# A change to a kernel

A Trainium2 kernel in Tile for eight cores. Each change is traced through the code before it is run; then its result is given, and at the end why.

## The inputs

From the reference program:

~~~python
D_MODEL = 1024
BATCH = 1
SEQ = 1024
DEPTH = 1
CHUNK = 128
PLE_DIM = 256
A_HEADS = 8
A_HEAD_DIM = 64
A_WIDTH = A_HEADS * A_HEAD_DIM
B_GROUPS = 4
B_GROUP_DIM = 128
B_WIDTH = B_GROUPS * B_GROUP_DIM
C_GROUPS = 8
C_GROUP_DIM = 64
C_WIDTH = C_GROUPS * C_GROUP_DIM
CONV_WIDTH = 31
N_BRANCHES = 3
LN_EPS = 1e-5
DEEPNORM_ALPHA = (2 * DEPTH) ** 0.25
DEEPNORM_BETA = (8 * DEPTH) ** -0.25
IN_SIZES = (A_WIDTH, A_WIDTH, A_WIDTH, B_WIDTH, B_WIDTH, C_WIDTH, C_WIDTH, C_WIDTH,
            N_BRANCHES * D_MODEL, D_MODEL)
IN_WIDTH = sum(IN_SIZES)
kernel_name = "hybrid_gmlp_fnet_conformer_deepnorm"
_first_inputs = setup_float32
_narrow_inputs = setup_float32
~~~

The reference program's inputs, by name, type and shape, before any split over the cores:

~~~text
x: bfloat16 [1, 1024, 1024]
p: bfloat16 [1, 1, 1024, 256]
w_in: bfloat16 [1, 1024, 8192]
b_in: bfloat16 [1, 8192]
a_ln_g: bfloat16 [1, 512]
a_ln_b: bfloat16 [1, 512]
a_ws: bfloat16 [1, 8, 128, 128]
a_bs: bfloat16 [1, 8, 128]
c_conv_w: bfloat16 [1, 31, 512]
c_conv_b: bfloat16 [1, 512]
c_ln_g: bfloat16 [1, 512]
c_ln_b: bfloat16 [1, 512]
w_pa: bfloat16 [1, 512, 1024]
w_pb: bfloat16 [1, 512, 1024]
w_pc: bfloat16 [1, 512, 1024]
w_out: bfloat16 [1, 1024, 1024]
b_out: bfloat16 [1, 1024]
w_ple: bfloat16 [1, 256, 1024]
ln_g: bfloat16 [1, 1024]
ln_b: bfloat16 [1, 1024]
~~~

## The kernel

This version passes the check below.

~~~python
import numpy as np
import ml_dtypes
from concourse import bass, mybir
from concourse.libnrt import PhysicalAddress, get_dma_mask_from_physical, logical_to_physical_core_id
BF = mybir.dt.bfloat16
F32 = mybir.dt.float32
AF = mybir.ActivationFunctionType
OP = mybir.AluOpType
EPS = 1e-5
ALPHA = 2.0 ** 0.25
GROUPS = [list(range(8))]
def input_shard_spec():
    c8 = ("core_a", "core_b", "hbm")
    return {
        "c_conv_w": (None, None, c8),
        "c_conv_b": (None, c8),
        "c_ln_g": (None, c8),
        "c_ln_b": (None, c8),
        "p": (None, None, ("core_a", "core_b"), None),
    }
def _dbg(nc, name, ap):
    pass
def _consts():
    bf = ml_dtypes.bfloat16
    k = np.zeros((128, 2048), np.float64)
    off = {}
    pos = 0
    def put(name, m):
        nonlocal pos
        k[: m.shape[0], pos : pos + m.shape[1]] = m
        off[name] = (pos, m.shape[0], m.shape[1])
        pos += m.shape[1]
    j = np.arange(128)
    row = 2 * (j % 64) + j // 64
    perm = np.zeros((128, 128))
    perm[row, j] = 1
    put("perm", perm)
    put("ident", np.eye(128))
    put("mask", np.tile(np.eye(64), (2, 1)))
    for ee in range(2):
        s = np.zeros((31, 34))
        for mi in range(34):
            t = 31 + ee - mi
            if 0 <= t < 31:
                s[t, mi] = 0.5
        put(f"tap{ee}", s)
    split = pos
    ang = 2 * np.pi * np.outer(j, j) / 128
    put("cs", np.concatenate([np.cos(ang), np.sin(ang)], 1) / np.sqrt(128))
    put("mean", np.kron(np.eye(2), np.full((64, 64), 1 / 64)))
    put("blk2", np.kron(np.eye(2), np.full((64, 1), 1 / 64)))
    put("ones", np.ones((1, 128)))
    dft = np.zeros((2, 128, 2306))
    m = np.arange(512).reshape(256, 2).T.reshape(512)
    cc, sc = np.cos(ang) / np.sqrt(128), np.sin(ang) / np.sqrt(128)
    for h in range(2):
        for ft in range(2):
            a = 2 * np.pi * (np.outer(128 * ft + row, 2 * m + h) % 1024) / 1024
            dft[h, :, 1024 * ft : 1024 * ft + 512] = np.cos(a) / 32
            dft[h, :, 1024 * ft + 512 : 1024 * ft + 1024] = -np.sin(a) / 32
        dft[h, :, 2048:2304] = np.concatenate([-sc, cc] if h else [cc, sc], 1)
        dft[h, :, 2304] = 1 - 2 * h
        dft[h, :, 2305] = 2 - 2 * h
    return k[:, :pos].astype(bf), off, split, dft.astype(bf)
def kernel(tc, ins, outs):
    nc = tc.nc
    kc, off, split, dftc = _consts()
    kc_d = nc.inline_tensor(kc, name="kconst")
    dft_d = nc.inline_tensor(dftc, name="dftconst")
    sel_d = nc.inline_tensor(np.kron(np.eye(8), np.ones((1, 64))).astype(ml_dtypes.bfloat16), name="selconst")
    x, w_in, b_in = ins["x"], ins["w_in"], ins["b_in"]
    recvU = nc.dram_tensor("recvU", [8 * 8192], BF, kind="Internal")
    recvC = nc.dram_tensor("recvC", [8 * 8192], BF, kind="Internal")
    pid = nc.sync.partition_id()
    g = pid // 2
    h = pid % 2
    pp = nc.gpsimd.partition_id()
    gp = pp // 2
    with tc.sbuf_pool(name="sb", bufs=1) as sb, tc.psum_pool(name="ps", bufs=8) as ps:
        ntile = [0]
        def T(shape, dt=BF, name=None, tag=None):
            ntile[0] += 1
            return sb.tile(shape, dt, name=name or f"t{ntile[0]}", **({"tag": tag} if tag else {}))
        def PS(shape=(128, 512), dt=F32):
            ntile[0] += 1
            return ps.tile(list(shape), dt, name=f"ps{ntile[0]}", tag="bank")
        kt_ = T([128, kc.shape[1] - split], name="kc")
        permt = T([128, split], name="permt")
        def K(name):
            o, r, w = off[name]
            if o < split:
                return permt[0:r, o : o + w]
            return kt_[0:r, o - split : o - split + w]
        warm = T([128, 1], F32, "warm")
        nc.vector.memset(warm[:], 0.0)
        nc.scalar.activation(warm[:], warm[:], AF.Gelu_apprx_tanh)
        hp = T([128, 528], name="hp")
        nc.vector.memset(hp[:], 0.0)
        mhalf = T([128, 8], F32, "mhalf")
        nc.vector.memset(mhalf[:], -0.5)
        wz = T([128, 512], name="wz")
        nc.vector.memset(wz[:], 0.0)
        wps_ = PS()
        for i in range(17):
            nc.tensor.matmul(wps_[:, 0:128], lhsT=wz[:, 0:128], rhs=wz[:, 0:128], start=(i == 0), stop=(i == 16))
        nc.tensor.matmul(wps_[:], lhsT=wz[:, 0:128], rhs=wz[:], start=True, stop=True)
        ld = nc.sync.dma_start
        sd = nc.gpsimd.dma_start
        b2 = b_in[0]
        b2v = b2.rearrange("(a b) -> a b", b=512)
        cw = T([31, 64], name="cw")
        sd(out=cw[:], in_=ins["c_conv_w"][0])
        bvB = T([128, 64], name="bvB")
        sd(out=bvB[:], in_=b2[bass.ds(pp * 64 + 512, 64)].unsqueeze(0).to_broadcast([128, 64]))
        brow = T([16, 2, 64], name="brow")
        for s in range(2):
            sd(out=brow[3 * s : 3 * s + 3, :, :],
               in_=b2v[5 * s : 5 * s + 3, bass.ds(pp * 64, 64)].unsqueeze(1).to_broadcast([3, 2, 64]))
        for i, nm in enumerate(("c_conv_b", "c_ln_g", "c_ln_b")):
            sd(out=brow[6 + i : 7 + i, :, :], in_=ins[nm][0:1, :].unsqueeze(1).to_broadcast([1, 2, 64]))
        sd(out=brow[9:11, :, :], in_=b2v[3:5, bass.ds(gp * 128, 128)].rearrange("a (e c) -> a e c", e=2))
        hp_ = pp % 2
        sgn = T([128, 2], name="sgn")
        sd(out=sgn[:], in_=dft_d[bass.ds(hp_, 1), :, 2304:2306].rearrange("a p n -> (a p) n"))
        mrow = T([12, 128], name="mrow")
        b3 = b2[4096:7168].rearrange("(i h t d) -> h i t d", i=3, h=2, t=4)
        for i in range(3):
            sd(out=mrow[4 * i : 4 * i + 4, :], in_=b3[bass.ds(hp_, 1), i].rearrange("a t d -> (a t) d"))
        plb = T([128, 512], name="plb")
        sd(out=plb[:], in_=b2[bass.ds(hp_ * 512 + 7168, 512)].unsqueeze(0).to_broadcast([128, 512]))
        abs_ = T([8, 128], name="abs")
        sd(out=abs_[:], in_=ins["a_bs"][0])
        selt = T([8, 512], name="selt")
        sd(out=selt[:], in_=sel_d[:, :])
        ld(out=permt[:], in_=kc_d[:, 0:split])
        xnt = [T([128, 2, 1024], name=f"xn{b}") for b in range(4)]
        xn = [xnt[b // 2][:, b % 2, :] for b in range(8)]
        rcv = [[xnt[2 * w + gr][:].rearrange("p a b -> p (a b)").rearrange("p (r c) -> p r c", r=4) for gr in range(2)] for w in range(2)]
        wv3 = w_in[0].rearrange("(kt k) n -> k kt n", k=128)
        segs = {}
        def seg(nm, o, stride):
            t = T([128, 8, stride], name=f"w_{nm}")
            ld(out=t[:], in_=wv3[:, :, bass.ds((pid if stride == 64 else g) * stride + o, stride)])
            segs[nm] = t
        after = {3: [("glu", 3072, 64), ("val", 2560, 64)], 5: [("v", 512, 64)], 7: [("u", 0, 64)]}
        for b in range(8):
            ld(out=xn[b], in_=x[0, 128 * b : 128 * b + 128, :])
            for a in after.get(b, ()):
                seg(*a)
        ld(out=kt_[:], in_=kc_d[:, split:])
        seg("bz", 1536, 128)
        seg("cg", 3584, 64)
        seg("ag", 1024, 64)
        dft = T([128, 2306], name="dft", tag="r8c")
        ld(out=dft[:], in_=dft_d[bass.ds(h, 1), :, :].rearrange("a p n -> (a p) n"))
        seg("bg", 2048, 128)
        wm = T([128, 8, 3, 512], name="wm")
        for i in range(3):
            ld(out=wm[:, :, i, :], in_=wv3[:, :, bass.ds(h * 512 + (4096 + 1024 * i), 512)])
        xT, banks, wconv, bias, sg = _front(tc, nc, T, PS, K, xn, segs, bvB, wps_, brow, cw, sgn)
        grecv = T([128, 12, 128], BF, "grecv")
        paW = T([128, 2, 512], BF, "paW")
        vn = T([128, 8, 64], name="vn")
        ybT = T([128, 8, 64], name="ybT")
        with tc.collective(replica_groups=GROUPS, sems=11,
                           shared_outs=[recvU[:], recvC[:], vn[:], ybT[:], grecv[:], paW[:], *[t[:] for t in xnt]]) as cc:
            _body(tc, nc, locals())
        orow = outs[0][0].rearrange("(r m w) (n c) -> w n m r c", r=8, w=2, n=2)
        for w in range(2):
            for gr in range(2):
                for n in range(2):
                    (ld if n or not w else nc.scalar.dma_start)(
                        out=orow[w, n, :, 4 * gr : 4 * gr + 4, :], in_=rcv[w][gr][64 * n : 64 * n + 64])
def _front(tc, nc, T, PS, K, xn, segs, bvB, vbank, brow, cw, sgn):
    V, PE, AC, PL = (_InOrder(tc, e) for e in (nc.vector, nc.tensor, nc.scalar, nc.gpsimd))
    mm = PE.matmul
    xT = T([128, 8, 8, 128], name="xT")
    banks = {nm: PS() for nm in ("glu", "val")}
    banks["v"] = vbank
    def proj(nm, half):
        p = banks[nm]
        for kt in range(8):
            for e in range(2):
                mm(p[64 * e : 64 * e + 64, 256 * half : 256 * half + 256], lhsT=segs[nm][:, kt, :],
                                 rhs=xT[:, kt, 4 * half : 4 * half + 4, 64 * e : 64 * e + 64],
                                 start=(kt == 0), stop=(kt == 7), tile_position=(0, 64 * e), skip_group_check=True)
    def projv(blocks):
        p = banks["v"]
        for s in blocks:
            for kt in range(8):
                mm(p[:, 64 * s : 64 * s + 64], lhsT=xT[:, kt, s, :], rhs=segs["v"][:, kt, :],
                                 start=False, stop=(kt == 7), skip_group_check=True)
    ident = K("ident")
    BGLU, BZ = 4, 9
    def conv_weights():
        wps = PS([128, 34])
        for e in range(2):
            mm(wps[64 * e : 64 * e + 64, :], lhsT=cw[:], rhs=K(f"tap{e}"), start=True, stop=True, tile_position=(0, 64 * e))
        wsh = T([128, 34], BF, "wsh")
        V.tensor_copy(wsh[:], wps[:])
        wconv = T([128, 17, 128], BF, "wconv")
        PL.tensor_tensor(wconv[:].rearrange("p d (e c) -> p (d e) c", e=2), K("mask").unsqueeze(1).to_broadcast([128, 34, 64]),
                         wsh[:].unsqueeze(2).to_broadcast([128, 34, 64]), OP.mult)
        return wconv
    def biases():
        bps = PS([128, 48], BF)
        PE.transpose(bps[:, 0:11], brow[0:11].rearrange("r e c -> r (e c)"), ident[0:11, 0:11])
        bias = T([128, 16], F32, "bias")
        V.tensor_copy(bias[:, 0:11], bps[:, 0:11])
        sg = T([128, 4], F32, "sg")
        V.tensor_copy(sg[:, 0:2], sgn[:])
        V.tensor_scalar(sg[:, 2:3], bias[:, BZ : BZ + 1], sg[:, 1:2], None, OP.mult)
        V.tensor_scalar(sg[:, 3:4], bias[:, BGLU : BGLU + 1], 0.5, None, OP.mult)
        return bias, sg
    for b in range(8):
        tp = PS([128, 8, 128], BF)
        for kt in range(8):
            PE.transpose(tp[:, kt, :], xn[b][:, 128 * kt : 128 * kt + 128], K("perm"))
        V.tensor_copy(xT[:, 0:5, b, :], tp[:, 0:5, :])
        AC.copy(xT[:, 5:8, b, :], tp[:, 5:8, :])
        if b == 0:
            wconv = conv_weights()
        if b == 3:
            V.tensor_copy(banks["v"][:].rearrange("p (s d) -> p s d", s=8), bvB[:].unsqueeze(1).to_broadcast([128, 8, 64]))
        if b == 3:
            proj("glu", 0)
            proj("val", 0)
        if b == 5:
            projv(range(2))
            bias, sg = biases()
    projv(range(2, 6))
    proj("glu", 1)
    proj("val", 1)
    projv(range(6, 8))
    return xT, banks, wconv, bias, sg
def _body(tc, nc, L):
    hp, mhalf = L["hp"], L["mhalf"]
    (T, PS, K, xn, segs, brow, bvrow, cw, dft, wm, mrow, plb, abs_, selt, grecv, paW, xnt, rcv, xT, h, ld, wv3, b2) = (
        L[n] for n in "T PS K xn segs brow bvB cw dft wm mrow plb abs_ selt grecv paW xnt rcv xT h ld wv3 b2".split())
    recvU, recvC, vn, ybT, cc, ins, pid = (L[n] for n in "recvU recvC vn ybT cc ins pid".split())
    x = ins["x"]
    ident, perm, ones = K("ident"), K("perm"), K("ones")
    V, PE, AC, PL = (_InOrder(tc, e) for e in (nc.vector, nc.tensor, nc.scalar, nc.gpsimd))
    mm = PE.matmul
    ld = _InOrder(tc, nc.sync).dma_start
    wp = {}
    def load_wp(nm, parts=(0, 1)):
        if parts[0] == 0:
            wp[nm] = T([128, 4, 2, 512], BF, nm, "r8c" if nm == "w_pa" else None)
        for i in parts:
            ld(out=wp[nm][:, :, i, :],
               in_=ins[nm][0].rearrange("(kt k) n -> k kt n", k=128)[:, :, bass.ds((512 - h * 512) if i else h * 512, 512)])
    BU, BG_, BVAL, BGLU, BCG, BCONV, BLG, BLB, BZ, BBG = 0, 2, 3, 4, 5, 6, 7, 8, 9, 10
    mb = T([128, 12], F32, "mb")
    wconv, bias, sg = L["wconv"], L["bias"], L["sg"]
    def bcol(i):
        return bias[:, i : i + 1]
    def proj64(nm):
        p = PS()
        for kt in range(8):
            for e in range(2):
                mm(p[64 * e : 64 * e + 64, :], lhsT=segs[nm][:, kt, :], rhs=xT[:, kt, :, 64 * e : 64 * e + 64],
                   start=(kt == 0), stop=(kt == 7), tile_position=(0, 64 * e))
        return p
    p_glu = L["banks"]["glu"]
    tgl = T([128, 512], BF, "tgl", "s1kb")
    AC.activation(tgl[:], p_glu[:], AF.Tanh, bias=sg[:, 3:4], scale=0.5)
    tgl1 = T([128, 512], BF, "tgl1", "s1k")
    V.tensor_scalar(tgl1[:], tgl[:], 1.0, None, OP.add)
    p_val = L["banks"]["val"]
    V.scalar_tensor_tensor(hp[:, 8:520], p_val[:], bcol(BVAL), tgl1[:], OP.add, OP.mult)
    p_v = L["banks"]["v"]
    vs = T([128, 8, 64], name="vs")
    AC.activation(vs[:].rearrange("p s d -> p (s d)"), p_v[:], AF.Gelu_apprx_tanh)
    pl = PL.dma_start
    pp, hp_ = L["pp"], L["hp_"]
    wple = T([128, 2, 512], BF, "wple")
    pl(out=wple[:], in_=ins["w_ple"][0].rearrange("(kt k) n -> k kt n", k=128)[:, :, bass.ds(hp_ * 512, 512)])
    ws = T([128, 8, 128], BF, "ws")
    pl(out=ws[:].rearrange("p a k -> p (a k)"), in_=ins["a_ws"][0].rearrange("h (q a) k -> (h q) (a k)", a=8))
    pn = T([128, 2, 256], BF, "pn")
    pl(out=pn[:, 0, :], in_=ins["p"][0, 0, bass.ds(hp_ * 128, 128), :])
    pl(out=pn[:, 1, :], in_=ins["p"][0, 0, bass.ds(128 - hp_ * 128, 128), :])
    xpm = T([128, 8, 4, 128], name="xpm", tag="r8a")
    for kt in range(0, 8, 2):
        tmpx = T([128, 2, 4, 128], BF, "tmpx", "tmpx")
        V.tensor_scalar(tmpx[:], xT[:, kt : kt + 2, 4:8, :], sg[:, 0:1], None, OP.mult)
        V.tensor_tensor(xpm[:, kt : kt + 2], xT[:, kt : kt + 2, 0:4, :], tmpx[:], OP.add)
    p_c = PS()
    for d in range(17):
        mm(p_c[:], lhsT=wconv[:, 16 - d], rhs=hp[:, d : d + 512], start=(d == 0), stop=(d == 16))
    hc = T([128, 512], BF, "hc", "s1kb")
    AC.activation(hc[:], p_c[:], AF.Identity, bias=bcol(BCONV))
    p_u = proj64("u")
    us = T([128, 512], name="us")
    AC.activation(us[:], p_u[:], AF.Gelu_apprx_tanh, bias=bcol(BU))
    p_m = PS()
    mm(p_m[:], lhsT=K("mean"), rhs=hc[:], start=True, stop=True)
    dd = T([128, 512], name="dd")
    V.tensor_tensor(dd[:], hc[:], p_m[:], OP.subtract)
    sq = T([128, 512], name="sq")
    V.tensor_tensor(sq[:], dd[:], dd[:], OP.mult)
    p_z = PS()
    for kt in range(8):
        mm(p_z[:], lhsT=segs["bz"][:, kt, :], rhs=xpm[:, kt].rearrange("k f q -> k (f q)"), start=(kt == 0), stop=(kt == 7))
    zT = T([128, 512], name="zT")
    AC.activation(zT[:], p_z[:], AF.Identity, bias=sg[:, 2:3])
    p_var = PS([128, 8])
    for m in range(4):
        mm(p_var[:, 2 * m : 2 * m + 2], lhsT=sq[:, 128 * m : 128 * m + 128], rhs=K("blk2"), start=True, stop=True, skip_group_check=True)
    ve = T([128, 8], F32, "ve")
    V.tensor_scalar(ve[:], p_var[:], EPS, None, OP.add)
    pv = nc.vector.partition_id()
    hv = pv % 2
    xpar = T([128, 8, 512], name="xpar")
    for kt in range(0, 8, 4):
        V.tensor_copy(xpar[:, kt : kt + 4].rearrange("k kt (s j) -> k (kt s) j", s=8),
                      xT[:, kt : kt + 4].rearrange("k kt s j -> k (kt s) j")[:, :, bass.ds(hv * 64, 64)])
    rs = T([128, 8], F32, "rs")
    rsi = PL.tensor_tensor(rs[:], ve[:], mhalf[:], OP.pow)
    with tc.issue_after(rsi.ins):
        cc.remote_dma_broadcast_einops(vn[:], vs[:], remote_sem=cc.sems[1], rearrange="R (e m) S d -> S (m e) R d", sizes={"e": 2})
    lnv = T([128, 2, 512], BF, "lnv")
    pl(out=lnv[:, 0, :], in_=ins["a_ln_g"][0:1, :].to_broadcast([128, 512]))
    pl(out=lnv[:, 1, :], in_=ins["a_ln_b"][0:1, :].to_broadcast([128, 512]))
    xo = T([128, 2, 512], BF, "xo")
    xrow = x[0].rearrange("(s m w) (n c) -> s n m w c", s=8, w=2, n=2)
    for n in range(2):
        pl(out=xo[64 * n : 64 * n + 64], in_=xrow[bass.ds(pp, 1), n].rearrange("a m w c -> (a m) w c"))
    vecs = T([128, 3, 512], BF, "vecs")
    for i, nm in enumerate(("b_out", "ln_g", "ln_b")):
        for n in range(2):
            pl(out=vecs[64 * n : 64 * n + 64, i, :], in_=ins[nm][0:1, 512 * n : 512 * n + 512].to_broadcast([64, 512]))
    rsb = T([128, 8, 64], name="rsb")
    V.tensor_copy(rsb[:], rs[:].unsqueeze(2).to_broadcast([128, 8, 64]))
    p_cg = proj64("cg")
    cgs = T([128, 512], name="cgs")
    AC.activation(cgs[:], p_cg[:], AF.Silu, bias=bcol(BCG))
    p_pq = [PS(), PS()]
    for i, tab in enumerate((K("cs"), dft[:, 2048:2304])):
        for f in range(2):
            mm(p_pq[i][:, 256 * f : 256 * f + 256], lhsT=zT[:, 128 * (2 * i + f) : 128 * (2 * i + f) + 128], rhs=tab, start=True, stop=True, skip_group_check=True)
    pqB = T([128, 512], BF, "pqB")
    AC.copy(pqB[:], p_pq[1][:])
    pq = T([128, 2, 512], name="pq")
    V.tensor_tensor(pq[:, 0, :], p_pq[0][:], pqB[:], OP.add)
    V.tensor_tensor(pq[:, 1, :], p_pq[0][:], pqB[:], OP.subtract)
    p_r = PS()
    for m in range(4):
        mm(p_r[:, 128 * m : 128 * m + 128], lhsT=rsb[:, 2 * m : 2 * m + 2, :].rearrange("p a b -> p (a b)"), rhs=ident, start=True, stop=True, skip_group_check=True)
    nd = T([128, 512], BF, "nd", "s1k")
    V.tensor_tensor(nd[:], dd[:], p_r[:], OP.mult)
    sc = T([128, 512], name="sc")
    AC.activation(sc[:], nd[:], AF.Silu, bias=bcol(BLB), scale=bcol(BLG))
    yc = T([128, 512], name="yc")
    V.tensor_tensor(yc[:], sc[:],
                    cgs[:], OP.mult)
    xp2 = T([128, 8, 2, 2, 64], name="xp2")
    xTk = xT[:].rearrange("k kt s j -> k kt (s j)")
    pq_ = (pv // 2) * 2 + (1 - hv)
    for w in range(2):
        V.tensor_copy(xp2[:, :, w, 0, :], xTk[:, :, bass.ds(pv * 128 + 64 * w, 64)])
        V.tensor_copy(xp2[:, :, w, 1, :], xTk[:, :, bass.ds(pq_ * 128 + 64 * w, 64)])
    p_ag = proj64("ag")
    ags = T([128, 512], name="ags")
    AC.activation(ags[:], p_ag[:], AF.Silu, bias=bcol(BG_))
    ug = T([128, 512], name="ug")
    V.tensor_tensor(ug[:], us[:],
                    ags[:], OP.mult)
    p_y = PS()
    for mp in range(2):
        for f in range(2):
            for t in range(2):
                mm(p_y[:, 256 * mp : 256 * mp + 256], lhsT=pq[:, mp, 256 * f + 128 * t : 256 * f + 128 * t + 128],
                   rhs=dft[:, 1024 * f + 512 * t + 256 * mp : 1024 * f + 512 * t + 256 * mp + 256],
                   start=(f == 0 and t == 0), stop=(f == 1 and t == 1), skip_group_check=True)
    p_bg = PS()
    for kt in range(8):
        mm(p_bg[:], lhsT=segs["bg"][:, kt, :], rhs=xpar[:, kt, :], start=(kt == 0), stop=(kt == 7))
    bgs = T([128, 512], name="bgs")
    AC.activation(bgs[:], p_bg[:], AF.Silu, bias=bcol(BBG))
    yb = T([128, 512], name="yb")
    V.tensor_tensor(yb[:].rearrange("p (mi mp) -> p mp mi", mp=2), p_y[:].rearrange("p (mp mi) -> p mp mi", mp=2),
                    bgs[:].rearrange("p (mi mp) -> p mp mi", mp=2), OP.mult)
    blocks = "R (e d) S m -> S (R d e m)"
    ycf, ugf, ybf = (t[:].rearrange("p (s m) -> p s m", s=8) for t in (yc, ug, yb))
    rC, rU = (t[:].rearrange("(i r d j) -> r d i j", i=4, r=2, d=64) for t in (recvC, recvU))
    ugT = T([128, 4, 128], name="ugT")
    ycT = T([128, 4, 128], name="ycT")
    cc.remote_dma_broadcast_einops(recvC[:], ycf, remote_sem=cc.sems[0], rearrange=blocks, sizes={"e": 2})
    cc.remote_dma_broadcast_einops(recvU[:], ugf, remote_sem=cc.sems[10], rearrange=blocks, sizes={"e": 2})
    cc.remote_dma_broadcast_einops(ybT[:], ybf, remote_sem=cc.sems[2], rearrange="R f S j -> S f R j")
    cc.wait_inc(cc.sems[1], 16, acquire=[vn[:]])
    cc.wait_inc(cc.sems[0], 16, acquire=[recvC[:]])
    cc.wait_inc(cc.sems[10], 16, acquire=[recvU[:]])
    cc.wait_inc(cc.sems[2], 16, acquire=[ybT[:]])
    wpl = T([128, 8, 512], BF, "wpl", "r8a")
    ld(out=wpl[:], in_=wv3[:, :, bass.ds(h * 512 + 7168, 512)])
    load_wp("w_pc")
    for r in range(2):
        ld(out=ycT[64 * r : 64 * r + 64], in_=rC[r])
        ld(out=ugT[64 * r : 64 * r + 64], in_=rU[r])
    load_wp("w_pb")
    load_wp("w_pa")
    _dbg(nc, "yc", ycf)
    _dbg(nc, "yb", ybf)
    _dbg(nc, "ug", ugf)
    _dbg(nc, "vs", vs[:])
    V.tensor_copy(p_bg[:], plb[:])
    V.tensor_copy(p_ag[:], plb[:])
    pairm = T([128, 128], F32, "pairm")
    one_eps = T([1, 130], F32, "one_eps")
    V.memset(one_eps[:, 0:128], 1.0)
    V.memset(one_eps[:, 128:129], 0.0)
    V.memset(one_eps[:, 129:130], EPS)
    V.tensor_scalar(pairm[:].rearrange("p (n m) -> p n m", n=2), K("mask").unsqueeze(1).to_broadcast([128, 2, 64]), 1 / 1024, None, OP.mult)
    wsT = T([128, 8, 128], BF, "wsT")
    pw = PS([128, 8, 128], BF)
    for hh in range(8):
        PE.transpose(pw[:, hh, :], ws[:, hh, :], ident)
    for e in range(2):
        V.tensor_copy(wsT[:].rearrange("k h (e q a) -> k e h q a", e=2, a=4)[:, e],
                      pw[:].rearrange("k (a e) (h q) -> k e h q a", e=2, h=8)[:, e])
    bps2 = PS([128, 16], BF)
    PE.transpose(bps2[:, 0:12], mrow[:], ident[0:12, 0:12])
    V.tensor_scalar(mb[:], bps2[:, 0:12], 0.5, None, OP.mult)
    gt = T([128, 12, 128], name="gt")
    gsend = T([128, 12, 128], name="gsend")
    res = T([128, 2, 512], F32, "res")
    for w in range(2):
        V.scalar_tensor_tensor(res[:, w, :], xo[:, w, :], ALPHA, vecs[:, 0, :], OP.mult, OP.add)
    pt = PS([128, 2, 2, 128], BF)
    for s in range(2):
        for i in range(2):
            PE.transpose(pt[:, s, i, :], pn[:, s, 128 * i : 128 * i + 128], perm)
    pT = T([128, 2, 2, 2, 64], name="pT")
    for w in range(2):
        for s in range(2):
            V.tensor_scalar(pT[:, w, :, s, :], pt[:, s, :, 64 * w : 64 * w + 64], 0.5, None, OP.mult)
    for grp in range(6):
        p = PS()
        for i in range(2):
            t = 2 * grp + i
            for kt in range(8):
                mm(p[:, 256 * i : 256 * i + 256], lhsT=wm[:, kt, t // 4, 128 * (t % 4) : 128 * (t % 4) + 128],
                   rhs=xp2[:, kt].rearrange("k w s m -> k (w s m)"), start=(kt == 0), stop=(kt == 7), skip_group_check=True)
        for i in range(2):
            t = 2 * grp + i
            pw_ = p[:, 256 * i : 256 * i + 256].rearrange("p (w s m) -> p s w m", w=2, s=2)
            AC.activation(gt[:, t, :].rearrange("p (w m) -> p w m", w=2), pw_[:, 0], AF.Tanh, bias=mb[:, t : t + 1], scale=0.5)
            last_gate = AC.activation(gsend[:, t, :].rearrange("p (w m) -> p w m", w=2), pw_[:, 1], AF.Tanh, bias=mb[:, t : t + 1], scale=0.5)
    vf = vn[:].rearrange("p r d -> p (r d)")
    st = T([128, 6], F32, "st")
    V.bn_stats(st[:], vf)
    ag2 = T([128, 2], F32, "ag2")
    V.bn_aggr(ag2[:], st[:])
    v1 = T([128, 1], F32, "v1")
    V.tensor_scalar(v1[:], ag2[:, 1:2], EPS, None, OP.add)
    rv = T([128, 1], F32, "rv")
    rvi = PL.tensor_tensor(rv[:], v1[:], mhalf[:, 0:1], OP.pow)
    va = T([128, 512], BF, "va", "s1k")
    V.tensor_scalar(va[:], vf, ag2[:, 0:1], rv[:], OP.subtract, OP.mult)
    V.tensor_tensor(va[:], va[:], lnv[:, 0, :], OP.mult)
    V.tensor_tensor(va[:], va[:], lnv[:, 1, :], OP.add)
    with tc.issue_after(rvi.ins):
        for tgt, arm in _arms(tc, 1):
            cc.remote_dma(grecv[:], gsend[:], remote_sem=cc.sems[3], **tgt)
    tpl = T([128, 512], name="tpl")
    psend = T([128, 2, 512], name="psend")
    def ple(w):
        p = (p_bg, p_ag)[w]
        for kt in range(8):
            mm(p[:], lhsT=xp2[:, kt, w].rearrange("k s m -> k (s m)"), rhs=wpl[:, kt, :], start=False, stop=(kt == 7), skip_group_check=True)
        act = AC.activation(tpl[:], p[:], AF.Tanh, scale=0.5)
        p2 = PS()
        for kt in range(2):
            mm(p2[:], lhsT=pT[:, w, kt].rearrange("p s m -> p (s m)"), rhs=wple[:, kt, :], start=(kt == 0), stop=(kt == 1))
        return act, V.scalar_tensor_tensor(psend[:, w, :], tpl[:], 1.0, p2[:], OP.add, OP.mult)
    def ple_send(w):
        for tgt, arm in _arms(tc, 1):
            par = arm.logical % 2
            dst = paW[64 * par : 64 * par + 64, w, :]
            cc.remote_dma(dst, psend[64:128, w, :], remote_sem=cc.sems[4 + w], **tgt)
            nc.gpsimd.dma_start(out=dst, in_=psend[0:64, w, :])
    first_ple, _ = ple(0)
    with tc.issue_after(rvi.ins):
        ple_send(0)
    cc.wait_inc(cc.sems[3], NENG, acquire=[grecv[:]])
    cc.wait_inc(cc.sems[4], NENG, acquire=[paW[:, 0, :]])
    wo = T([128, 8, 1024], BF, "wo")
    wos = ins["w_out"][0].rearrange("(hh kt k) n -> k hh kt n", k=128, hh=2)
    for i, hh in enumerate((h, 1 - h)):
        d = ld(out=wo[:, 4 * i : 4 * i + 4, :], in_=wos[:, bass.ds(hh, 1)].rearrange("k a kt n -> k (a kt) n"))
        if i:
            tc.add_manual_dep(d.ins, first_ple.ins.name, mybir.DependencyInfo(mybir.DependencyClass.Sync, mybir.DependencyReason.DATA))
    yaT = T([128, 4, 128], name="yaT")
    p_x = PS()
    absj = abs_[:].rearrange("h (m e) -> h e m", e=2)
    for i in range(4):
        mm(p_x[:, 128 * i : 128 * i + 128], lhsT=selt[:, 128 * i : 128 * i + 128], rhs=absj, start=True, stop=False, skip_group_check=True)
        for r in range(2):
            hd = 2 * i + r
            mm(p_x[64 * r : 64 * r + 64, 128 * i : 128 * i + 128], lhsT=va[:, 64 * hd : 64 * hd + 64], rhs=wsT[:, hd, :],
               start=False, stop=True, tile_position=(0, 64 * r), skip_group_check=True)
    V.tensor_tensor(yaT[:].rearrange("p i j -> p (i j)"), p_x[:], ugT[:].rearrange("p i j -> p (i j)"), OP.mult)
    PL.tensor_tensor(res[:, 0, :], paW[:, 0, :], res[:, 0, :], OP.add)
    mg = T([128, 8, 128], name="mg")
    moving = {
        "w_pc": lambda kt, w: ycT[:, kt, 64 * w : 64 * w + 64],
        "w_pb": lambda kt, w: ybT[:, 2 * kt + w, :],
        "w_pa": lambda kt, w: yaT[:, kt, 64 * w : 64 * w + 64],
    }
    def merged(w, *halves):
        for hf in halves or (0, 1):
            msl = mg[:, 4 * hf : 4 * hf + 4, 64 * w : 64 * w + 64]
            for bi, (nm, gi) in enumerate((("w_pc", 2), ("w_pb", 1), ("w_pa", 0))):
                p = PS([128, 4, 64])
                for i in range(4):
                    for kt in range(4):
                        mm(p[:, i, :], lhsT=wp[nm][:, kt, hf, 128 * i : 128 * i + 128], rhs=moving[nm](kt, w),
                           start=(kt == 0), stop=(kt == 3), skip_group_check=True)
                gsl = (gt, grecv)[hf][:, 4 * gi : 4 * gi + 4, 64 * w : 64 * w + 64]
                if bi == 0:
                    V.scalar_tensor_tensor(msl, gsl, 1.0, p[:], OP.add, OP.mult)
                else:
                    tm = T([128, 4, 64], BF, name=f"tm{w}{hf}{bi}", tag=f"tm{bi}")
                    V.scalar_tensor_tensor(tm[:], gsl, 1.0, p[:], OP.add, OP.mult)
                    V.tensor_tensor(msl, msl, tm[:], OP.add)
    def out_mm(w):
        bank = PS()
        for kt in range(8):
            for n in range(2):
                mm(bank[64 * n : 64 * n + 64, :], lhsT=mg[:, kt, 64 * w : 64 * w + 64], rhs=wo[:, kt, 512 * n : 512 * n + 512],
                   start=(kt == 0), stop=(kt == 7), tile_position=(0, 64 * n))
        return bank
    def stats(w, bank):
        fin = T([128, 512], F32, f"fin{w}")
        acc = T([128, 2], F32, f"acc{w}")
        V.scalar_tensor_tensor(fin[:], bank[:], 0.5, res[:, w, :], OP.mult, OP.add, accum_out=acc[:, 0:1])
        AC.activation(tpl[:], fin[:], AF.Square, accum_out=acc[:, 1:2])
        return fin, acc
    def pair_mean(acc):
        p_s = PS([128, 2])
        mm(p_s[:], lhsT=one_eps[:, 0:128], rhs=one_eps[:, 128:130], start=True, stop=False)
        mm(p_s[:], lhsT=pairm[:], rhs=acc[:], start=False, stop=True)
        return p_s
    def rstd(w, p_s):
        mv = T([128, 2], F32, f"mv{w}")
        V.tensor_scalar(mv[:, 0:1], p_s[:, 0:1], -1.0, None, OP.mult)
        V.scalar_tensor_tensor(mv[:, 1:2], mv[:, 0:1], mv[:, 0:1], p_s[:, 1:2], OP.mult, OP.subtract, reverse1=True)
        return mv, PL.tensor_tensor(mv[:, 1:2], mv[:, 1:2], mhalf[:, 0:1], OP.pow)
    def send_out(w, after):
        with tc.issue_after(after.ins):
            for tgt, arm in _arms(tc, None):
                r = arm.logical % 8
                inbound = tgt.pop("inbound")
                if r:
                    cc.remote_dma(rcv[w][r // 4][:, r % 4, :], rcv[w][0][:, 0, :], remote_sem=cc.sems[6 + 2 * w + r // 4], **tgt)
                else:
                    for gr, lo in ((0, 1), (1, 0)):
                        cc.wait_inc(cc.sems[6 + 2 * w + gr], sum(inbound[4 * gr + lo : 4 * gr + 4]), acquire=[rcv[w][gr][:, lo:4, :]])
    merged(0)
    ple(1)
    bank0 = out_mm(0)
    fin0, acc0 = stats(0, bank0)
    with tc.issue_after(rvi.ins):
        ple_send(1)
    cc.wait_inc(cc.sems[5], NENG, acquire=[paW[:, 1, :]])
    resi = PL.tensor_tensor(res[:, 1, :], paW[:, 1, :], res[:, 1, :], OP.add)
    merged(1, 0)
    mv0, _ = rstd(0, pair_mean(acc0))
    nb0 = T([128, 1], F32, "nb0")
    nb0i = PL.tensor_tensor(nb0[:], mv0[:, 0:1], mv0[:, 1:2], OP.mult)
    n0 = T([128, 512], BF, "n0")
    AC.activation(n0[:], fin0[:], AF.Identity, bias=nb0[:], scale=mv0[:, 1:2])
    merged(1, 1)
    V.tensor_tensor(n0[:], n0[:], vecs[:, 1, :], OP.mult)
    V.tensor_tensor(rcv[0][0][:, 0, :], n0[:], vecs[:, 2, :], OP.add)
    send_out(0, nb0i)
    bank1 = out_mm(1)
    fin1, acc1 = stats(1, bank1)
    mv1, pow1 = rstd(1, pair_mean(acc1))
    V.scalar_tensor_tensor(fin1[:], fin1[:], mv1[:, 0:1], vecs[:, 1, :], OP.add, OP.mult)
    V.scalar_tensor_tensor(rcv[1][0][:, 0, :], fin1[:], mv1[:, 1:2], vecs[:, 2, :], OP.mult, OP.add)
    send_out(1, pow1)
NENG = 16
class _InOrder:
    def __init__(self, tc, engine):
        self.tc, self.engine, self.last = tc, engine, None
    def __getattr__(self, name):
        call = getattr(self.engine, name)
        def traced(*args, **kwargs):
            ins = self.tc.keep_in_program_order(call(*args, **kwargs))
            if self.last is not None:
                self.tc.add_manual_dep(ins.ins, self.last, mybir.DependencyInfo(mybir.DependencyClass.NoSync, mybir.DependencyReason.DATA))
            self.last = ins.ins.name
            return ins
        return traced
def _arms(tc, xor):
    for arm in tc.SwitchCoreId([mybir.EngineType.Pool], n=128):
        r = arm.logical % 8
        phys = [logical_to_physical_core_id(arm.logical - r + i, node_id_4=arm.node_id_4, trn_type="TRN2") for i in range(8)]
        to = 0 if xor is None else r ^ xor
        pa = PhysicalAddress.from_phys(phys[to], node_id=arm.node_id_4)
        tgt = dict(pid=pa.pnc, routing_id=pa.rid, dma_engine_mask=get_dma_mask_from_physical(arm.pa.phys, phys[to]))
        if xor is None:
            tgt["inbound"] = [get_dma_mask_from_physical(s, phys[0]).bit_count() for s in phys]
        else:
            assert tgt["dma_engine_mask"].bit_count() == NENG
        yield tgt, arm
~~~

## The check

Each version is built for the chip and then run in the instruction-level simulator with its race detector on. The run must end, and the outputs must be finite and agree with the reference within bounds. A version can fail by a data race, a semaphore race, a deadlock, NaN or inf, wrong values, a read of memory that it has not written, or a refusal by the build. The simulator fills memory that was never written with NaN and refuses most reads of bytes that still belong to an earlier tile. Tile gives a tile its slot at its first write; tiles of one tag take their slots in the order in which the code first writes them, while other ready work may be reordered; a deadlock over slots is found when the kernel is built. The race detector takes semaphore waits and drains, with what follows from them, as order. Queue order serves between TensorE's matmuls and transposes, except in the row-tile case below; on another engine it does not order a compute instruction's write after an earlier compute instruction's read, whatever the distance. It also counts as data races, when nothing orders them, two engines on one PSUM bank and 32-partition quadrant, reads included; two matmuls from different row tiles of one tiling mode into one bank and quadrant; and two Pool instructions in which different Q7 cores both read or both write the same 16 partitions, the cores being counted from each operand's start partition. A wait on an engine's compute instruction covers its earlier compute instructions. Most reads of SBUF or PSUM bytes last written under another tensor's name are refused, padding included.

## Change 1, to the kernel above

~~~diff
--- before.py
+++ after.py
@@ -104,66 +104,84 @@
         for i in range(17):
             nc.tensor.matmul(wps_[:, 0:128], lhsT=wz[:, 0:128], rhs=wz[:, 0:128], start=(i == 0), stop=(i == 16))
         nc.tensor.matmul(wps_[:], lhsT=wz[:, 0:128], rhs=wz[:], start=True, stop=True)
-        ld = nc.sync.dma_start
-        sd = nc.gpsimd.dma_start
-        b2 = b_in[0]
-        b2v = b2.rearrange("(a b) -> a b", b=512)
-        cw = T([31, 64], name="cw")
-        sd(out=cw[:], in_=ins["c_conv_w"][0])
-        bvB = T([128, 64], name="bvB")
-        sd(out=bvB[:], in_=b2[bass.ds(pp * 64 + 512, 64)].unsqueeze(0).to_broadcast([128, 64]))
-        brow = T([16, 2, 64], name="brow")
-        for s in range(2):
-            sd(out=brow[3 * s : 3 * s + 3, :, :],
-               in_=b2v[5 * s : 5 * s + 3, bass.ds(pp * 64, 64)].unsqueeze(1).to_broadcast([3, 2, 64]))
-        for i, nm in enumerate(("c_conv_b", "c_ln_g", "c_ln_b")):
-            sd(out=brow[6 + i : 7 + i, :, :], in_=ins[nm][0:1, :].unsqueeze(1).to_broadcast([1, 2, 64]))
-        sd(out=brow[9:11, :, :], in_=b2v[3:5, bass.ds(gp * 128, 128)].rearrange("a (e c) -> a e c", e=2))
-        hp_ = pp % 2
-        sgn = T([128, 2], name="sgn")
-        sd(out=sgn[:], in_=dft_d[bass.ds(hp_, 1), :, 2304:2306].rearrange("a p n -> (a p) n"))
-        mrow = T([12, 128], name="mrow")
-        b3 = b2[4096:7168].rearrange("(i h t d) -> h i t d", i=3, h=2, t=4)
-        for i in range(3):
-            sd(out=mrow[4 * i : 4 * i + 4, :], in_=b3[bass.ds(hp_, 1), i].rearrange("a t d -> (a t) d"))
-        plb = T([128, 512], name="plb")
-        sd(out=plb[:], in_=b2[bass.ds(hp_ * 512 + 7168, 512)].unsqueeze(0).to_broadcast([128, 512]))
-        abs_ = T([8, 128], name="abs")
-        sd(out=abs_[:], in_=ins["a_bs"][0])
-        selt = T([8, 512], name="selt")
-        sd(out=selt[:], in_=sel_d[:, :])
-        ld(out=permt[:], in_=kc_d[:, 0:split])
-        xnt = [T([128, 2, 1024], name=f"xn{b}") for b in range(4)]
-        xn = [xnt[b // 2][:, b % 2, :] for b in range(8)]
-        rcv = [[xnt[2 * w + gr][:].rearrange("p a b -> p (a b)").rearrange("p (r c) -> p r c", r=4) for gr in range(2)] for w in range(2)]
-        wv3 = w_in[0].rearrange("(kt k) n -> k kt n", k=128)
-        segs = {}
-        def seg(nm, o, stride):
-            t = T([128, 8, stride], name=f"w_{nm}")
-            ld(out=t[:], in_=wv3[:, :, bass.ds((pid if stride == 64 else g) * stride + o, stride)])
-            segs[nm] = t
-        after = {3: [("glu", 3072, 64), ("val", 2560, 64)], 5: [("v", 512, 64)], 7: [("u", 0, 64)]}
-        for b in range(8):
-            ld(out=xn[b], in_=x[0, 128 * b : 128 * b + 128, :])
-            for a in after.get(b, ()):
-                seg(*a)
-        ld(out=kt_[:], in_=kc_d[:, split:])
-        seg("bz", 1536, 128)
-        seg("cg", 3584, 64)
-        seg("ag", 1024, 64)
-        dft = T([128, 2306], name="dft", tag="r8c")
-        ld(out=dft[:], in_=dft_d[bass.ds(h, 1), :, :].rearrange("a p n -> (a p) n"))
-        seg("bg", 2048, 128)
-        wm = T([128, 8, 3, 512], name="wm")
-        for i in range(3):
-            ld(out=wm[:, :, i, :], in_=wv3[:, :, bass.ds(h * 512 + (4096 + 1024 * i), 512)])
-        xT, banks, wconv, bias, sg = _front(tc, nc, T, PS, K, xn, segs, bvB, wps_, brow, cw, sgn)
+        xT = T([128, 8, 8, 128], name="xT")
+        xnt = [T([128, 2048], name=f"land{b}") for b in range(4)]
+        for t in xnt:
+            nc.vector.memset(t[:], 0.0)
+        rcv = [[xnt[2 * w + gr][:].rearrange("p (r c) -> p r c", r=4) for gr in range(2)] for w in range(2)]
         grecv = T([128, 12, 128], BF, "grecv")
         paW = T([128, 2, 512], BF, "paW")
         vn = T([128, 8, 64], name="vn")
         ybT = T([128, 8, 64], name="ybT")
-        with tc.collective(replica_groups=GROUPS, sems=11,
-                           shared_outs=[recvU[:], recvC[:], vn[:], ybT[:], grecv[:], paW[:], *[t[:] for t in xnt]]) as cc:
+        with tc.collective(replica_groups=GROUPS, sems=11 + len(CHUNKS),
+                           shared_outs=[xT[:], recvU[:], recvC[:], vn[:], ybT[:], grecv[:], paW[:], *[t[:] for t in xnt]]) as cc:
+            ld = _InOrder(tc, nc.sync).dma_start
+            sd = _InOrder(tc, nc.gpsimd).dma_start
+            ld(out=permt[:, 0:128], in_=kc_d[:, 0:128])
+            xown = T([128, 1024], name="xown", tag="r2a")
+            for i in range(2):
+                ld(out=xown[:, 512 * i : 512 * i + 512], in_=x[0, bass.ds(pid * 128, 128), 512 * i : 512 * i + 512])
+            wv3 = w_in[0].rearrange("(kt k) n -> k kt n", k=128)
+            segs = {}
+            def seg(nm, o, stride):
+                t = T([128, 8, stride], name=f"w_{nm}")
+                segs[nm] = t
+                return ld(out=t[:], in_=wv3[:, :, bass.ds((pid if stride == 64 else g) * stride + o, stride)])
+            for a in (("glu", 3072, 64), ("val", 2560, 64), ("u", 0, 64), ("v", 512, 64)):
+                seg(*a)
+            ld(out=permt[:, 128:split], in_=kc_d[:, 128:split])
+            b2 = b_in[0]
+            b2v = b2.rearrange("(a b) -> a b", b=512)
+            cw = T([31, 64], name="cw")
+            sd(out=cw[:], in_=ins["c_conv_w"][0])
+            bvB = T([128, 64], name="bvB")
+            sd(out=bvB[:], in_=b2[bass.ds(pp * 64 + 512, 64)].unsqueeze(0).to_broadcast([128, 64]))
+            brow = T([16, 2, 64], name="brow")
+            for s in range(2):
+                last = sd(out=brow[3 * s : 3 * s + 3, :, :],
+                          in_=b2v[5 * s : 5 * s + 3, bass.ds(pp * 64, 64)].unsqueeze(1).to_broadcast([3, 2, 64]))
+            hp_ = pp % 2
+            V, PE, AC = (_InOrder(tc, e) for e in (nc.vector, nc.tensor, nc.scalar))
+            tp = PS([128, 8, 128], BF)
+            for kt in range(8):
+                PE.transpose(tp[:, kt, :], xown[:, 128 * kt : 128 * kt + 128], K("perm"))
+            xl = T([128, 8, 128], name="xl", tag="r2b")
+            for i, (lo, hi) in enumerate(CHUNKS):
+                (AC.copy if i == 2 else V.tensor_copy)(xl[:, lo:hi, :], tp[:, lo:hi, :])
+            with tc.issue_after(last.ins):
+                for i, (lo, hi) in enumerate(CHUNKS):
+                    sent = cc.remote_dma_broadcast_einops(xT[:, lo:hi], xl[:, lo:hi], remote_sem=cc.sems[11 + i], repeat="R p k j -> S p k R j")
+            mark = T([1, 1], F32, "mark")
+            marked = _InOrder(tc, nc.gpsimd).memset(mark[:], 0.0)
+            for i, (lo, hi) in enumerate(CHUNKS):
+                cc.wait_inc(cc.sems[11 + i], 16, acquire=[xT[:, lo:hi]])
+            for i, nm in enumerate(("c_conv_b", "c_ln_g", "c_ln_b")):
+                sd(out=brow[6 + i : 7 + i, :, :], in_=ins[nm][0:1, :].unsqueeze(1).to_broadcast([1, 2, 64]))
+            sd(out=brow[9:11, :, :], in_=b2v[3:5, bass.ds(gp * 128, 128)].rearrange("a (e c) -> a e c", e=2))
+            sgn = T([128, 2], name="sgn")
+            sd(out=sgn[:], in_=dft_d[bass.ds(hp_, 1), :, 2304:2306].rearrange("a p n -> (a p) n"))
+            d = ld(out=kt_[:], in_=kc_d[:, split:])
+            tc.add_manual_dep(d.ins, marked.ins.name, mybir.DependencyInfo(mybir.DependencyClass.Sync, mybir.DependencyReason.DATA))
+            seg("bz", 1536, 128)
+            seg("cg", 3584, 64)
+            seg("ag", 1024, 64)
+            dft = T([128, 2306], name="dft", tag="r8c")
+            ld(out=dft[:], in_=dft_d[bass.ds(h, 1), :, :].rearrange("a p n -> (a p) n"))
+            seg("bg", 2048, 128)
+            wm = T([128, 8, 3, 512], name="wm")
+            for i in range(3):
+                ld(out=wm[:, :, i, :], in_=wv3[:, :, bass.ds(h * 512 + (4096 + 1024 * i), 512)])
+            banks, wconv, bias, sg = _front(tc, nc, T, PS, K, xT, segs, bvB, wps_, wz, brow, cw, sgn)
+            mrow = T([12, 128], name="mrow")
+            b3 = b2[4096:7168].rearrange("(i h t d) -> h i t d", i=3, h=2, t=4)
+            for i in range(3):
+                sd(out=mrow[4 * i : 4 * i + 4, :], in_=b3[bass.ds(hp_, 1), i].rearrange("a t d -> (a t) d"))
+            plb = T([128, 512], name="plb")
+            sd(out=plb[:], in_=b2[bass.ds(hp_ * 512 + 7168, 512)].unsqueeze(0).to_broadcast([128, 512]))
+            abs_ = T([8, 128], name="abs")
+            sd(out=abs_[:], in_=ins["a_bs"][0])
+            selt = T([8, 512], name="selt")
+            sd(out=selt[:], in_=sel_d[:, :])
             _body(tc, nc, locals())
         orow = outs[0][0].rearrange("(r m w) (n c) -> w n m r c", r=8, w=2, n=2)
         for w in range(2):
@@ -171,25 +189,20 @@
                 for n in range(2):
                     (ld if n or not w else nc.scalar.dma_start)(
                         out=orow[w, n, :, 4 * gr : 4 * gr + 4, :], in_=rcv[w][gr][64 * n : 64 * n + 64])
-def _front(tc, nc, T, PS, K, xn, segs, bvB, vbank, brow, cw, sgn):
+CHUNKS = ((0, 1), (1, 2), (2, 4), (4, 6), (6, 8))
+def _front(tc, nc, T, PS, K, xT, segs, bvB, vbank, wz, brow, cw, sgn):
     V, PE, AC, PL = (_InOrder(tc, e) for e in (nc.vector, nc.tensor, nc.scalar, nc.gpsimd))
     mm = PE.matmul
-    xT = T([128, 8, 8, 128], name="xT")
-    banks = {nm: PS() for nm in ("glu", "val")}
+    banks = {nm: PS() for nm in ("glu", "val", "u")}
     banks["v"] = vbank
-    def proj(nm, half):
-        p = banks[nm]
-        for kt in range(8):
-            for e in range(2):
-                mm(p[64 * e : 64 * e + 64, 256 * half : 256 * half + 256], lhsT=segs[nm][:, kt, :],
-                                 rhs=xT[:, kt, 4 * half : 4 * half + 4, 64 * e : 64 * e + 64],
-                                 start=(kt == 0), stop=(kt == 7), tile_position=(0, 64 * e), skip_group_check=True)
-    def projv(blocks):
-        p = banks["v"]
-        for s in blocks:
-            for kt in range(8):
-                mm(p[:, 64 * s : 64 * s + 64], lhsT=xT[:, kt, s, :], rhs=segs["v"][:, kt, :],
-                                 start=False, stop=(kt == 7), skip_group_check=True)
+    def proj(nm, kt):
+        for e in range(2):
+            mm(banks[nm][64 * e : 64 * e + 64, :], lhsT=segs[nm][:, kt, :], rhs=xT[:, kt, :, 64 * e : 64 * e + 64],
+               start=(kt == 0), stop=(kt == 7), tile_position=(0, 64 * e), skip_group_check=True)
+    def projv(kt):
+        for s in range(8):
+            mm(vbank[:, 64 * s : 64 * s + 64], lhsT=xT[:, kt, s, :], rhs=segs["v"][:, kt, :],
+               start=False, stop=(kt == 7), skip_group_check=True)
     ident = K("ident")
     BGLU, BZ = 4, 9
     def conv_weights():
@@ -212,37 +225,28 @@
         V.tensor_scalar(sg[:, 2:3], bias[:, BZ : BZ + 1], sg[:, 1:2], None, OP.mult)
         V.tensor_scalar(sg[:, 3:4], bias[:, BGLU : BGLU + 1], 0.5, None, OP.mult)
         return bias, sg
-    for b in range(8):
-        tp = PS([128, 8, 128], BF)
-        for kt in range(8):
-            PE.transpose(tp[:, kt, :], xn[b][:, 128 * kt : 128 * kt + 128], K("perm"))
-        V.tensor_copy(xT[:, 0:5, b, :], tp[:, 0:5, :])
-        AC.copy(xT[:, 5:8, b, :], tp[:, 5:8, :])
-        if b == 0:
-            wconv = conv_weights()
-        if b == 3:
-            V.tensor_copy(banks["v"][:].rearrange("p (s d) -> p s d", s=8), bvB[:].unsqueeze(1).to_broadcast([128, 8, 64]))
-        if b == 3:
-            proj("glu", 0)
-            proj("val", 0)
-        if b == 5:
-            projv(range(2))
+    scratch = PS()
+    for i in range(WARM):
+        mm(scratch[:, 0:128], lhsT=wz[:, 0:128], rhs=wz[:, 0:128], start=(i == 0), stop=(i == WARM - 1))
+    wconv = conv_weights()
+    V.tensor_copy(vbank[:].rearrange("p (s d) -> p s d", s=8), bvB[:].unsqueeze(1).to_broadcast([128, 8, 64]))
+    for lo, hi in CHUNKS:
+        if lo == 4:
             bias, sg = biases()
-    projv(range(2, 6))
-    proj("glu", 1)
-    proj("val", 1)
-    projv(range(6, 8))
-    return xT, banks, wconv, bias, sg
+        for nms in (("glu", "val"), ("u", "v")):
+            for kt in range(lo, hi):
+                for nm in nms:
+                    projv(kt) if nm == "v" else proj(nm, kt)
+    return banks, wconv, bias, sg
 def _body(tc, nc, L):
     hp, mhalf = L["hp"], L["mhalf"]
-    (T, PS, K, xn, segs, brow, bvrow, cw, dft, wm, mrow, plb, abs_, selt, grecv, paW, xnt, rcv, xT, h, ld, wv3, b2) = (
-        L[n] for n in "T PS K xn segs brow bvB cw dft wm mrow plb abs_ selt grecv paW xnt rcv xT h ld wv3 b2".split())
+    (T, PS, K, segs, brow, bvrow, cw, dft, wm, mrow, plb, abs_, selt, grecv, paW, xnt, rcv, xT, h, ld, wv3, b2) = (
+        L[n] for n in "T PS K segs brow bvB cw dft wm mrow plb abs_ selt grecv paW xnt rcv xT h ld wv3 b2".split())
     recvU, recvC, vn, ybT, cc, ins, pid = (L[n] for n in "recvU recvC vn ybT cc ins pid".split())
     x = ins["x"]
     ident, perm, ones = K("ident"), K("perm"), K("ones")
     V, PE, AC, PL = (_InOrder(tc, e) for e in (nc.vector, nc.tensor, nc.scalar, nc.gpsimd))
     mm = PE.matmul
-    ld = _InOrder(tc, nc.sync).dma_start
     wp = {}
     def load_wp(nm, parts=(0, 1)):
         if parts[0] == 0:
@@ -291,7 +295,7 @@
         mm(p_c[:], lhsT=wconv[:, 16 - d], rhs=hp[:, d : d + 512], start=(d == 0), stop=(d == 16))
     hc = T([128, 512], BF, "hc", "s1kb")
     AC.activation(hc[:], p_c[:], AF.Identity, bias=bcol(BCONV))
-    p_u = proj64("u")
+    p_u = L["banks"]["u"]
     us = T([128, 512], name="us")
     AC.activation(us[:], p_u[:], AF.Gelu_apprx_tanh, bias=bcol(BU))
     p_m = PS()
@@ -466,7 +470,7 @@
         for tgt, arm in _arms(tc, 1):
             cc.remote_dma(grecv[:], gsend[:], remote_sem=cc.sems[3], **tgt)
     tpl = T([128, 512], name="tpl")
-    psend = T([128, 2, 512], name="psend")
+    psend = T([128, 2, 512], name="psend", tag="r2a")
     def ple(w):
         p = (p_bg, p_ag)[w]
         for kt in range(8):
@@ -534,7 +538,7 @@
                    start=(kt == 0), stop=(kt == 7), tile_position=(0, 64 * n))
         return bank
     def stats(w, bank):
-        fin = T([128, 512], F32, f"fin{w}")
+        fin = T([128, 512], F32, f"fin{w}", None if w else "r2b")
         acc = T([128, 2], F32, f"acc{w}")
         V.scalar_tensor_tensor(fin[:], bank[:], 0.5, res[:, w, :], OP.mult, OP.add, accum_out=acc[:, 0:1])
         AC.activation(tpl[:], fin[:], AF.Square, accum_out=acc[:, 1:2])
@@ -584,6 +588,7 @@
     V.scalar_tensor_tensor(rcv[1][0][:, 0, :], fin1[:], mv1[:, 1:2], vecs[:, 2, :], OP.mult, OP.add)
     send_out(1, pow1)
 NENG = 16
+WARM = 40
 class _InOrder:
     def __init__(self, tc, engine):
         self.tc, self.engine, self.last = tc, engine, None
~~~

### Trace

1. Hunks in order.
- Kernel head: the eight loads of `x` go. `xT` moves into the kernel and into `shared_outs`. `xnt` becomes four `[128, 2048]` tiles, set to zero. The collective now opens before the loads, with `sems=11 + len(CHUNKS)`. New tiles are `xown` (tag r2a), `xl` (tag r2b) and `mark`; new waits are on `cc.sems[11 + i]`.
- The loads of `mrow`, `plb`, `abs_` and `selt` move behind `_front`. `ld` and `sd` are now `_InOrder`.
- `_front`: `banks` gains "u", `proj` and `projv` run per kt, and a `scratch` bank takes `WARM` matmuls.
- `_body`: `xn` leaves the list of names, its own `ld` goes, and `p_u` comes from `banks`.
- `psend` takes tag r2a, `fin0` takes tag r2b, and `WARM = 40` is new.

2. Does `xT` hold the same values as before? The old code put `transpose(xn[b][:, 128kt..])` into `xT[:, kt, b, :]`. Now core R loads rows `pid * 128` to +127, transposes each kt with `K("perm")` into `tp[:, kt, :]`, copies to `xl[:, lo:hi, :]`, and sends with `"R p k j -> S p k R j"`. For chunk (0,1) the source is [128,1,128] and the destination is `xT[:, 0:1]` = [128,1,8,128], with R at the block index. Chunk (2,4) gives [128,2,128] into [128,2,8,128]; (6,8) likewise. The five chunks cover 0..7 once each. No S stands in the source, so every destination gets the same block. The index maps agree.

3. Do the semaphores add up? 11 + 5 = 16, so indices 11 to 15 exist. Each one takes one broadcast per core and one wait of 16. The broadcast into `vn`, also from all eight ranks, waits for 16. How the helper divides 16 over the senders is not printed. No semaphore has two waits or two rounds, so no foreign increment can meet a wait.

4. Can a peer write `xT` too early? Nothing local writes `xT`, and no local read precedes `wait_inc(cc.sems[11 + i], 16, acquire=[xT[:, lo:hi]])`. `vn` and `ybT` also enter `shared_outs` unwritten. The memsets of `xnt` stand before `tc.collective`, so entry comes after them in the text; the code of the entry handshake is left out. The memsets also give the final output reads written bytes on cores that receive nothing.

5. Can the cores wait on each other for ever? Pool: `cw`, `bvB`, two `brow` loads, the sends, the `mark` memset, then five waits. The sends need `xl`, which needs `tp`, which needs `xown` and `permt[:, 0:128]`, both loaded on sync before `d`. `d` waits for `marked`, which stands before the waits. So sync's later loads depend on the sends, and the sends depend on none of those loads. `wconv` on Pool needs `wsh`, hence `cw` and the tap columns, whose load `permt[:, 128:split]` also precedes `d`. No cycle shows.

6. Constants: `perm` occupies columns 0..127, so the first load covers the transposes. `ident`, `mask` and the taps lie in 128..split and come with the second load. `brow[0:11]` is read by `biases` after rows 0..5, 6..8 and 9..10 are loaded. `mrow`, `plb`, `abs_`, `selt` and `sgn` are all written in the text before their readers. Each name that `_body` takes from `locals()`, `pp` and `hp_` included, is bound.

7. PSUM slots, in order of first write: `wps_`, `tp`, `scratch`, conv `wps`, glu, val, u, `bps`. That is eight for eight slots. `p_c` takes a bank freed by `tp`; `p_m`, `p_z` and `p_var` can take those of `scratch`, conv `wps` and `bps`. `p_cg` needs another, and `tgl` releases glu before that. Both `p_val` and `p_v` are consumed early in `_body`, and `us` releases u ahead of `cgs` in ScalarE order. No slot cycle.

8. Accumulation. `proj` now writes all 512 columns with `start=(kt == 0)`; e=0 clears quadrants 0-1 and e=1 quadrants 2-3, and the Trainium skill's PSUM page has the clear reach only the quadrants written. Each bank holds one group per partition half, so interleaving glu with val crosses no zero region. The `rhs` is [128, 8, 64] = 512 columns. `vbank`: the last warm matmul covers the full bank with start=True and sets all bits; `bvB` is copied in, then all 64 `projv` matmuls have start=False. They add onto the bias, as written bits allow. `scratch` is never read.

9. `tp` is read by VectorE and, for i == 2, by ScalarE in one bank. Do they collide? Tile's bank tracker serializes pairs of engines on one bank within a tensor, so that closes.

10. Tags. `xown` is 1024×2 = 2048 B and `psend` 2×512×2 = 2048 B; `xl` 8×128×2 = 2048 B and `fin0` 512×4 = 2048 B. The first writes come in that order, and no padding differs. `psend` must follow the transposes, a local dependency. `fin0` overwrites a remote-send source: could a send to a slow peer still be reading? `fin0` needs `bank0`, hence `merged(0)`, hence `ycT`, loaded after `wait_inc(cc.sems[0], 16)`. Every peer's share of `recvC` is computed from its `xT`, after that peer had waited for this core's chunks. The order therefore holds across cores even without the release.

11. Space: the named tiles add up to about 208,950 B, and small ones (`bias`, `sg`, `mb`, `wsh`, statistics, padded to 32 B) bring it to about 209.8 kB, against about 212,800 B. The shared tags cancel the two new tiles; only `mark` grows it, by 32 B. It fits.

12. New operands: `mark` [1,1] is a Pool memset in SBUF at partition 0, and only core 0 touches it. DVE memsets of bf16 are legal. Loads on sync neither cast nor transpose in a new way. After the collective, `ld` carries a NoSync edge to the last `wo` load on the same engine, in program order; how the builder treats that edge past the collective's exit is not printed. `p_u` has the layout that `proj64` gave, [64e.., 8×64].

13. Weighed together, no place leads to a failure. The riskiest new access is the read of `xT` filled by peers; `cc.wait_inc(cc.sems[11 + i], 16, acquire=[xT[:, lo:hi]])` closes it. The reuse of `xl` by `fin0` comes next and is closed by the chain through `recvC`. What remains is unseen helper behaviour: the broadcast's increment count and the trailing `ld` edge. The forecast is that the version passes.

Verdict before the run: it passes the check (chance of passing: 79 in 100).

### Result

The version passed the check.

## Why change 1 passed

A near version read memory that it had not written, or went out of bounds:

~~~text
concourse.bass_interp.WorkerFailure: Worker process crashed during simulation: 2 (exit code 1)
Worker 2 raised RuntimeError: Attempt to read data for sbuf tensor land0_135 (id: 13) accessed memory that's partially uninitialized
~~~

From that version to this one:

~~~diff
--- before.py
+++ after.py
@@ -107,4 +107,6 @@
         xT = T([128, 8, 8, 128], name="xT")
         xnt = [T([128, 2048], name=f"land{b}") for b in range(4)]
+        for t in xnt:
+            nc.vector.memset(t[:], 0.0)
         rcv = [[xnt[2 * w + gr][:].rearrange("p (r c) -> p r c", r=4) for gr in range(2)] for w in range(2)]
         grecv = T([128, 12, 128], BF, "grecv")
~~~

The place that could most easily have broken is the output read. `rcv` is a view of `xnt`, and every core runs the closing `out=orow[w, n, ...], in_=rcv[w][gr][...]` over all four 512-column slots of each tile. In `send_out`, arms with `r` nonzero only push `rcv[w][0][:, 0, :]`; only the `r == 0` core is a receiver. On the seven others, each `rcv[w][0]` tile gets just slot 0 locally, and each `rcv[w][1]` tile gets nothing.

In the kernel before the change `xnt` held the loaded rows of `x`, through `ld(out=xn[b], ...)`, so every byte had been written. The change drops those loads. `nc.vector.memset(t[:], 0.0)` over the four tiles takes their place, ahead of `tc.collective`.

The near version lacks only that loop. Its message names worker 2 and `land0_135` as "partially uninitialized": this fits a tile with slot 0 written and slots 1 to 3 not. The message does not name the reading instruction, but the code leaves only one. `land0` is `rcv[0][0]`, and its only other read is the send of slot 0, which VectorE has written in full, so the failing read is the output DMA.

The deciding rule is the check's: most reads of memory never written are refused, the output DMA's here included. The zeros serve only the seven cores that receive nothing. On the receiving core the acquires over `rcv` order the reads of the remote slots.

On a chip. No chip run of this version is shown, and a pass in the simulator leaves that open.

The trace in hindsight. The forecast was right. Step 4 decided it: the memsets "give the final output reads written bytes on cores that receive nothing", which the near run bears out. The last step ranked `xT` as riskiest instead; its acquires do order the reads.

Step 5 is false in listing on Pool "the `mark` memset, then five waits": by default `cc.wait_inc` executes nothing and holds no engine, so Pool has zero waits there.

Step 3's open count is settled: eight senders add 2 each, 16 in all. Step 11's total recounts to 209,760 bytes, below the limit of about 212,800. Steps 4 (entry handshake) and 12 (the trailing `ld` edge) rested on unseen code; the pass shows no fault there.

To carry over. When a change replaces loaded buffers by landing buffers that only one core receives into, check what the other cores have written in every byte that the common output code reads.
